# A change to a kernel

A Trainium2 kernel in raw Bass. Each change is traced through the code before it is run; then its result is given, and at the end why.

## The inputs

From the reference program:

~~~python
D_MODEL = 1024
BATCH = 1
SEQ = 256
DEPTH = 1
CHUNK = 64
D_POOL = D_MODEL // 2
POOL_WINDOWS = (2, 4, 8, 16)
POOL_GROUPS = len(POOL_WINDOWS)
POOL_GROUP_DIM = D_POOL // POOL_GROUPS
D_CONV = D_MODEL // 2
CONV_WIDTH = 3
D_IN = D_POOL + 3 * D_CONV + 2 * D_MODEL
N_KEYS = 128
N_EXPERTS = N_KEYS * N_KEYS
PEER_HEADS = 8
PEER_QUERY_DIM = 256
PEER_HALF = PEER_QUERY_DIM // 2
PEER_TOPK = 16
PEER_TOKEN_BLOCK = 128
RMS_EPS = 1e-6
DEPTH_2 = 2
N_A_LAYERS = DEPTH_2 // 2
N_B_LAYERS = DEPTH_2 - N_A_LAYERS
MEM_LEN = 256
MEM_HEADS = 4
MEM_HEAD_DIM = 64
MEM_W = MEM_HEADS * MEM_HEAD_DIM
MIX_W = D_MODEL
MAIN_W = MIX_W - MEM_W
GLA_HEADS = 4
GLA_DV = MAIN_W // GLA_HEADS
GLA_DK = GLA_DV // 2
GLA_RANK = 16
GLA_GATE_NORM = 16.0
GLA_CHUNK = 16
NSA_HEADS = 12
NSA_GROUPS = 4
NSA_HEAD_DIM = MAIN_W // NSA_HEADS
NSA_REP = NSA_HEADS // NSA_GROUPS
CMP_BLOCK = 32
CMP_STRIDE = 16
CMP_HIDDEN = 128
SEL_BLOCK = 64
SEL_TOPK = 16
WINDOW = 512
Q_BLOCK = 64
REL_BUCKETS = 32
def setup_inputs(seed=0):
    out = dict(first_inputs(seed))
    for name, value in second_inputs(seed + 1).items():
        if name != "x":
            out[name + "_2"] = value
    return out
def setup_inputs(seed=0):
    import zlib
    import numpy as np
    out = dict(_drawn_inputs(seed))
    spreads = {}
    factors = {'pool_scale': 3.101,
     'norm_mix_2': 5.157,
     'norm_mem_2': 8.0,
     'norm_ffn_2': 4.96,
     'conv_b_2': 8.0,
     'gla_b_gate_2': 8.0,
     'gla_out_norm_2': 8.0,
     'kv_norm_2': 8.0,
     'cmp_pos_2': 20.031,
     'cmp_b1_2': 200.0,
     'cmp_b2_2': 200.0,
     'final_norm_2': 22.917,
     'rel_bias_2': 3.903}
    for name, (base, spread) in spreads.items():
        noise = np.random.default_rng([zlib.crc32(name.encode()), seed]).standard_normal(out[name].shape)
        drawn = base * np.exp(spread * noise) if base else spread * noise
        out[name] = jnp.asarray(drawn.astype(out[name].dtype))
    for name, factor in factors.items():
        out[name] = (out[name] * factor).astype(out[name].dtype)
    return out
~~~

## The kernel

This version passes the check below. Parts that the changes do not touch are left out, as marked.

~~~python
import concourse.bass as bass
from concourse import mybir
from contextlib import ExitStack
S = 256
D = 1024
KT = D // 128
TT = S // 128
HEADS, TOPK, NKEYS = 8, 16, 128
UNITS = TT * HEADS
NBUF = 8
DEEP = 4
PAIRS = TOPK // 2
RING = 4
SLOT = 24 * 128
FT = 2816 // 128
GH, DK, DV = 4, 96, 192
LEVELS = 9
NC = (S - 32) // 16 + 1
EPS = 1e-6
ACT_, DVE_ = "act", "dve"
# ... lines 21 to 25 left out
SLOT0 = {}
_n = 0
# ... lines 28 to 35 stand in the diff
          ("gla_gate", 2, ACT_), ("gla_qk1", 3, ACT_), ("gla_p0", 2, DVE_), ("gla_v0", 1, ACT_), ("gla_mq", 1, ACT_), ("gla_p1", 2, DVE_),
          ("gla_p2", 2, DVE_), ("gla_v1", 1, ACT_), ("gla_p3", 2, DVE_), ("gla_p4", 2, DVE_), ("gla_v2", 1, ACT_), ("gla_p5", 2, DVE_),
# ... lines 38 to 43 left out
GROUP0, TAKER, TAKEN = {}, [], []
for _name, _c, _e in GROUPS:
    GROUP0[_name] = len(TAKER)
    for _ in range(_c):
        TAKER.append(_e)
        TAKEN.append(TAKER.count(_e))
# ... lines 50 to 56 stand in the diff
        elif _name == "mix":
            USED.append(("group", GROUP0["mix"] + 2 * _s + 2))
# ... lines 59 to 64 left out
        elif _name in ("glalr", "glamq"):
# ... lines 66 to 70 left out
        elif _name == "glag":
            USED.append(("group", GROUP0[f"gla_g{_s}"] + 1))
        else:
# ... lines 74 to 80 stand in the diff
    PRM[_name] = _n
    _n += _w
# ... lines 83 to 89 stand in the diff
class Steps:
    def __init__(self, eng, sem):
        self.eng, self.sem, self.n, self.at = eng, sem, 0, None
    def __call__(self, ins):
        ins.then_inc(self.sem, 1)
        self.n += 1
    def join(self):
        self.eng.wait_ge(self.sem, self.n if self.at is None else self.at + (self.n - self.n0))
# ... lines 98 to 104 left out
def program(nc, a, out):
# ... lines 106 to 109 left out
    with ctx:
        def sb(name, shape, dt=f32):
            return ctx.enter_context(nc.sbuf_tensor(name, shape, dt))
        def sem(name):
            return ctx.enter_context(nc.semaphore(name))
        wring = sb("wring", [128, RING, SLOT])
        xT = sb("xT", [128, KT, S])
        hT = sb("hT", [128, KT, S])
        cst = sb("cst", [128, CST_W])
        prm = sb("prm", [128, PRM_W])
        memk = sb("memk", [128, 2, 2, S])
# ... lines 121 to 126 stand in the diff
        def phase(at=0):
            free["at"] = at
        def take(*shape, rows=128):
            n = 1
            for d in shape:
                n *= d
            o = free["at"]
            free["at"] += n
            assert free["at"] <= AW, free["at"]
            v = arena[0:rows, o:o + n]
            if len(shape) == 2:
                v = v.rearrange("p (a b) -> p a b", b=shape[1])
            if len(shape) == 3:
                v = v.rearrange("p (a b c) -> p a b c", b=shape[1], c=shape[2])
            if len(shape) == 4:
                v = v.rearrange("p (a b c d) -> p a b c d", b=shape[1], c=shape[2], d=shape[3])
            return v
        def C(name, w, rows=128):
            return cst[0:rows, CST[name]:CST[name] + w]
        def P(name, i=0, w=1, rows=128):
            return prm[0:rows, PRM[name] + i:PRM[name] + i + w]
        ident = C("ident", 128)
        phase()
        sq = take(KT, S)
        memT = take(KT, S)
        memn = [take(KT, S), take(KT, S)]
        sqm = take(KT, S)
# ... lines 154 to 161 left out
        zg = take(16, S)
        mixtmp = take(2, 2, S)
# ... lines 164 to 169 stand in the diff
        diag = take(4, 2, 128)
        wk = take(2, 128)
# ... lines 172 to 190 left out
        qTa = arena[:, 0:16 * S].rearrange("p (a b) -> p a b", b=S)
# ... lines 192 to 214 left out
        atts = take(2, 2)
        attr = take(2, 2)
# ... lines 217 to 222 stand in the diff
        fh = take(2, S)
        phase()
        sqE = take(KT, S)
        xn1 = take(KT, S)
        biasT = take(12, S)
        hank = take(12, S)
        biasC = take(2, S, rows=6 * NC)
        kvc = take(4, S)
# ... lines 231 to 253 left out
        w1_at = free["at"]
        w1 = take(2, LH, 128)
# ... lines 256 to 261 stand in the diff
        bank = [ctx.enter_context(nc.psum_tensor(f"bank{b}", [128, 512], f32)) for b in range(4)]
        wide = ctx.enter_context(nc.psum_tensor("wide", [128, 4, 512], f32))
        x_in = [sem("x_in0"), sem("x_in1")]
        prm_in = sem("prm_in")
        loaded = sem("loaded")
        more_in = sem("more_in")
        late = sem("late")
        w_full = [sem(f"w_full{r}") for r in range(RING)]
        group_full = sem("group_full")
        freed = {ACT_: sem("freed_by_act"), DVE_: sem("freed_by_dve")}
        zeroed = sem("zeroed")
        fence = {e: sem(f"fence_{e}") for e in ("pool", "dve")}
# ... lines 274 to 279 stand in the diff
        added = sem("added")
        h2_ready = sem("h2_ready")
        idx_ready, fs_ready, gexp_ready = sem("idx_ready"), sem("fs_ready"), sem("gexp_ready")
        g_full = [sem(f"g_full{b}") for b in range(NBUF)]
        dots, gelu, wts, diags, v_used = sem("dots"), sem("gelu"), sem("wts"), sem("diags"), sem("v_used")
        peer_out = sem("peer_out")
        onehot_in, bias_dram = sem("onehot_in"), sem("bias_dram")
        g_l, g_cs, g_dif, g_exp, g_qk, g_done, g_sq, g_out = [sem(n) for n in (
            "gate_logs", "gate_sums", "gla_to_middle", "gla_decay", "gla_decayed", "gla_summed", "gla_squared", "gla_out")]
        a_s, a_m, a_e, a_p, a_t, a_c, a_o, a_done = [sem(n) for n in (
            "att_scores", "att_max", "att_exp", "att_probs", "att_turned", "att_probsT", "att_sum", "att_out")]
        f_lin, f_conv, f_silu, f_hid, f_down, f_sum = [sem(n) for n in (
# ... lines 292 to 297 left out
        JOBS = [(0, "mem", h, 1) for h in range(4)]
# ... lines 299 to 310 left out
        def _(sp):
            for h in range(2):
# ... lines 313 to 319 stand in the diff
                    if name == "glalr":
                        sp.wait_ge(dots, TOPK * UNITS - 2)
                    if n0 + s >= RING:
                        kind, count = USED[n0 + s - RING]
                        sp.wait_ge(group_full if kind == "group" else f_down, more + count)
                    sp.dma_start(wring[:, (n0 + s) % RING, 0:width], a[name][slot]).then_inc(w_full[(n0 + s) % RING], 16)
# ... lines 326 to 337 stand in the diff
            for n in range(4):
                sp.wait_ge(normed, 8 * 10 + 2 * n + 2)
                sp.dma_start(out[:, 2 * n:2 * n + 2, :], hT[:, 2 * n:2 * n + 2, :]).then_inc(stored, 16)
            sp.wait_ge(stored, 64)
        @block.gpsimd
        def _(pool):
            def gather(u):
                pool.wait_ge(idx_ready, u + 1)
                pool.sem_inc(fence["pool"])
                for r in range(TOPK):
                    n = u * TOPK + r
                    if n >= NBUF:
                        pool.wait_ge(v_used, n - NBUF + 1)
                        pool.sem_inc(fence["pool"])
# ... lines 352 to 362 stand in the diff
            pool.wait_ge(normed, 40)
            pool.dma_start(reset, a["reset"]).then_inc(late, 16)
            pool.dma_start(lvmask, a["lvmask"]).then_inc(late, 16)
            for n in range(LEVELS - 1):
# ... lines 367 to 369 left out
                    pool.wait_ge(g_qk, n - 2)
                c = cs[0 if m <= 8 else 1].rearrange("p h (c j) -> p (h c) j", j=2 * m)
# ... lines 372 to 377 stand in the diff
            for i in range(6):
# ... lines 379 to 389 stand in the diff
            def copy(o, i, scale=1.0, func=ACT.Copy, bias=None):
                kw = {"bias": bias} if bias is not None else {}
                return nc.scalar.activation(o, i, func, scale=scale, **kw)
            def full(stage, i=0):
                act.wait_ge(group_full, GROUP0[stage] + i + 1)
                return bank[(GROUP0[stage] + i) % 4]
            def halves(b, rows=128):
                return b[0:rows, :].rearrange("p (a t) -> p a t", a=2)
            def square(o, i, wait, at):
                for n in range(4):
                    act.wait_ge(wait, at[n])
                    copy(o[:, 2 * n:2 * n + 2, :], i[:, 2 * n:2 * n + 2, :], func=ACT.Square).then_inc(squared, 1)
            def root(stage, i=0, rows=128, n=S):
                b = full(stage, i)[0:rows, 0:n]
                copy(b, b, func=ACT.Sqrt, bias=eps[0:rows]).then_inc(rooted, 1)
            act.preload_act_table(ACT.Sqrt)
            for n in range(4):
                act.wait_ge(x_in[n // 2], 16)
                copy(sq[:, 2 * n:2 * n + 2, :], xT[:, 2 * n:2 * n + 2, :], func=ACT.Square).then_inc(squared, 1)
            act.wait_ge(zeroed, 6)
# ... lines 410 to 424 stand in the diff
                copy(tb[:, 512 * i:512 * i + n], full("bias", i)[0:12, 0:n])\
                    .then_inc(freed[ACT_], 1)
            for i in range(2):
                b = full("poolmap", i)
                for j in range(2):
                    ins = copy(poolT[:, 2 * i + j, :], b[:, j * S:(j + 1) * S], scale=P("pool_scale", 2 * i + j))
                ins.then_inc(freed[ACT_], 1)
# ... lines 432 to 438 stand in the diff
                k = u % DEEP
# ... lines 440 to 442 left out
            def keep_scores(stage, i, t, c):
                u = t * HEADS + 2 * c
                copy(scores[:, u:u + 2, :], halves(full(stage, i))).then_inc(freed[ACT_], 1)
            def memory(i):
                dst = memv[:, i // 2] if i % 2 else memk[:, i // 2]
                copy(dst, halves(full("memkv", i))).then_inc(freed[ACT_], 1)
            def evict(u, p):
# ... lines 450 to 459 left out
                elif u in (3, 4) and p == 2:
# ... lines 461 to 467 stand in the diff
            exps(0)
# ... lines 469 to 499 left out
            def expo(J):
                layer, kind, h, tt = JOBS[J]
                E, _, m, s_, _, _, _ = job_bufs(layer)
                act.wait_ge(a_m, J + 1)
                for j in range(2):
                    src = wide[:, J % 2, j * S:(j + 1) * S]
# ... lines 506 to 510 left out
            def turned(J):
                layer, kind, h, tt = JOBS[J]
# ... lines 513 to 515 left out
            def summed(J):
                layer, kind, h, tt = JOBS[J]
# ... lines 518 to 583 left out
            def ffn(stage, layer):
                steps.join()
# ... lines 586 to 591 stand in the diff
                    wcol = PRM["ffn_w"] + layer * 132
                    bcol = PRM["ffn_b"] + layer * 44
                    for c in range(2):
                        if isinstance(j, int):
                            o = c * FT + j
                            w2_, b_ = prm[:, wcol + 3 * o + 2:wcol + 3 * o + 3], prm[:, bcol + o:bcol + o + 1]
                        else:
                            w2_ = prm[:, bass.ds(j * 3 + (wcol + 3 * c * FT + 2), 1)]
                            b_ = prm[:, bass.ds(j + (bcol + c * FT), 1)]
                        ins = copy(fy[:, k % 2, c, :], b[:, c * S:(c + 1) * S], func=ACT.Identity, scale=w2_, bias=b_)
                    ins.then_inc(f_lin, 1)
                def silu(j, k):
                    act.wait_ge(f_conv, j + (k0 + 1))
                    copy(fsa[:, k % 2, :], fy[:, k % 2, 0, :], func=ACT.Silu).then_inc(f_silu, 1)
                for j in range(2):
                    lin(j, j)
                    silu(j, j)
                with act.Fori(0, (FT - 2) // 4) as i:
                    for s in range(4):
                        lin(i * 4 + (s + 2), s + 2)
                        silu(i * 4 + (s + 2), s + 2)
# ... lines 613 to 615 left out
            ffn("ffn0", 0)
            act.preload_act_table(ACT.Sqrt)
# ... lines 618 to 623 stand in the diff
            for n in range(6):
                copy(biasT[:, 2 * n:2 * n + 2, :], halves(full("flip", n))).then_inc(freed[ACT_], 1)
# ... lines 626 to 695 left out
        def _(dve):
            steps = Steps(dve, sdve)
            V = nc.vector
            def full(stage, i=0):
                dve.wait_ge(group_full, GROUP0[stage] + i + 1)
                return bank[(GROUP0[stage] + i) % 4]
            def halves(b, rows=128):
                return b[0:rows, :].rearrange("p (a t) -> p a t", a=2)
            def norm(stage, src, outs):
                b = full(stage)
                norm.n += 1
                dve.wait_ge(rooted, norm.n)
                steps(V.reciprocal(b[:, 0:S], b[:, 0:S]))
                steps.join()
                for dst, gain, col in outs:
                    for k in range(KT):
                        V.scalar_tensor_tensor(out=dst[:, k, :], in0=src[:, k, :], scalar=P(gain, col + k), in1=b[:, 0:S],
# ... lines 713 to 729 stand in the diff
            for g in range(4):
                dst = zp[1 + g % 2]
# ... lines 732 to 734 left out
                steps(V.tensor_tensor(pooled[:, g, :], dst[:, g, 16:16 + S], invcnt[:, g, :], ALU.mult))
# ... lines 736 to 742 stand in the diff
                steps(V.tensor_scalar(cy[:, t, :], cu[:, t, 2:2 + S], P("conv_w", 3 * t + 2), None, ALU.mult))
# ... lines 744 to 749 left out
            V.tensor_tensor(convT, cy, zc[:, 4:8, :], ALU.mult).then_inc(conv_done, 1)
            dve.wait_ge(freed[ACT_], TAKEN[GROUP0["poolmap"] + 1])
            dve.wait_ge(conv_done, 1)
            for m in range(KT):
# ... lines 754 to 756 left out
                V.tensor_tensor(mixtmp[:, m % 2], halves(b), zg.rearrange("p (g k) t -> p g k t", g=2)[:, :, m, :],
# ... lines 758 to 774 stand in the diff
            def select(u, step):
                k = u % DEEP
                t, h = divmod(u, HEADS)
                src = [scores[:, u, p * NKEYS:(p + 1) * NKEYS] for p in range(2)]
                flat, flat_w = cand.rearrange("p a b -> p (a b)"), cw.rearrange("p a b -> p (a b)")
                oh = [onehot[:, p, :].rearrange("p (k i) -> p k i", k=16) for p in range(2)]
                if step == 0:
                    dve.wait_ge(freed[ACT_], TAKEN[score_group(t, h)])
# ... lines 783 to 836 left out
            def weigh(u):
                k = u % DEEP
                for r in range(TOPK):
# ... lines 840 to 842 left out
                    V.tensor_tensor_reduce(out=G[:, n % NBUF, 0:D], in0=G[:, n % NBUF, 0:D],
                                           in1=wide[:, 0:2, :].rearrange("p a b -> p (a b)"),
                                           scale=1.0, scalar=0.0, op0=ALU.mult, op1=ALU.add,
# ... lines 846 to 914 left out
            def maxi(J):
                layer, kind, h, tt = JOBS[J]
                m = job_bufs(layer)[2]
                dve.wait_ge(a_s, J + 1)
                src = wide[:, J % 2, :].rearrange("p (a s) -> p a s", a=2)
# ... lines 920 to 923 left out
            def probs(J):
                layer, kind, h, tt = JOBS[J]
# ... lines 926 to 958 left out
            for h in range(GH):
                b = full("gla_ms", h // 2)
                if h % 2 == 0:
                    norm.n += 1
                    dve.wait_ge(rooted, norm.n)
# ... lines 964 to 967 left out
                if h % 2:
                    dve.drain().then_inc(freed[DVE_], 1)
            steps.join()
            for h in range(GH):
                dve.wait_ge(freed[ACT_], TAKEN[GROUP0[f"gla_g{h}"]])
                for v in range(2):
                    j = 2 * h + v
# ... lines 975 to 982 stand in the diff
                wcol = PRM["ffn_w"] + layer * 132
                def tile(j, k):
                    dve.wait_ge(f_lin, j + (k0 + 1))
                    b = bank[(g0 + k) % 4]
                    for tap in (1, 0):
                        sh = 2 - tap
                        for c in range(2):
                            if isinstance(j, int):
                                o = wcol + 3 * (c * FT + j) + tap
                                w_ = prm[:, o:o + 1]
                            else:
                                w_ = prm[:, bass.ds(j * 3 + (wcol + 3 * c * FT + tap), 1)]
                            ins = V.scalar_tensor_tensor(out=fy[:, k % 2, c, sh:S], in0=b[:, c * S:c * S + S - sh], scalar=w_,
                                                         in1=fy[:, k % 2, c, sh:S], op0=ALU.mult, op1=ALU.add)
                            if tap == 0 and c == 0:
                                ins.then_inc(f_conv, 1)
                            elif tap == 0 and c == 1:
                                ins.then_inc(freed[DVE_], 1)
                            else:
                                steps(ins)
                        if tap:
                            steps.join()
                    dve.wait_ge(f_silu, j + (k0 + 1))
                    dve.wait_ge(freed[DVE_], j + (d0 + 1))
                    if not isinstance(j, int) or j >= 2 or layer:
                        dve.wait_ge(f_down, j + (k0 - 1))
                    V.tensor_tensor(fh[:, k % 2, :], fsa[:, k % 2, :], fy[:, k % 2, 1, :], ALU.mult).then_inc(f_hid, 1)
                for j in range(2):
                    tile(j, j)
                with dve.Fori(0, (FT - 2) // 4) as i:
                    steps.body(i, 0, 8)
                    for s in range(4):
                        tile(i * 4 + (s + 2), s + 2)
                    steps.left((FT - 2) // 4)
                dve.wait_ge(f_sum, layer + 1)
# ... lines 1018 to 1027 stand in the diff
                for base in range(2):
                    steps(V.tensor_scalar(gcmp[:, t, :].rearrange("p (g r b) -> p g r b", g=2, r=3)[:, :, :, base],
# ... lines 1030 to 1034 left out
            V.tensor_tensor(hb, b[:, 0:136].rearrange("p (k n) -> p k n", k=2)[:, :, 16], P("cmp_b1", 0, 2), ALU.add).then_inc(c_b, 1)
# ... lines 1036 to 1098 left out
                nsa_max(J)
            for J in range(len(NSA)):
# ... lines 1101 to 1108 stand in the diff
        def _(pe):
            MM = nc.tensor.matmul
            def begin(stage, i=0):
                g = GROUP0[stage] + i
                if g >= 4:
                    pe.wait_ge(freed[TAKER[g - 4]], TAKEN[g - 4])
                return bank[g % 4]
            def slot(name, i):
                n = SLOT0[name] + i
                pe.wait_ge(w_full[n % RING], 16 * (n // RING + 1))
                return wring[:, n % RING, :]
            def mean(stage, src, before):
                b = begin(stage)
                for k in range(KT):
                    if k % 2 == 0:
# ... lines 1124 to 1129 stand in the diff
                    for k in range(kt):
                        if norms is not None and m == 0:
                            pe.wait_ge(normed, norms + k + 1)
                        ins = MM(b[0:rows, m * S:(m + 1) * S], w[:, (m * kt + k) * width:(m * kt + k) * width + rows],
                                 src[:, k, :], start=k == 0, stop=k == kt - 1)
                return ins
# ... lines 1136 to 1152 stand in the diff
            for i in range(2):
                n = 512 if i == 0 else 384
# ... lines 1155 to 1164 left out
            for i in range(4):
                w = slot("mix", i)
                for j in range(2):
# ... lines 1168 to 1173 left out
                    done(ins)
            pe.wait_ge(mixed, 8)
# ... lines 1176 to 1184 stand in the diff
                                              hT[:, k, t * 128:(t + 1) * 128], ident)
                ins.then_inc(h2_ready, 1)
# ... lines 1187 to 1235 left out
            def score_head(stage, h, w):
                b = begin(stage)
                for t in range(TT):
                    for j in range(2):
                        hp = 2 * h + j
# ... lines 1241 to 1254 stand in the diff
                b = begin("wqc", i)
                done(project(slot("wqc", i), hT, b))
            w = slot("keysc", 0)
            pe.wait_ge(freed[ACT_], TAKEN[GROUP0["wqc"] + 1])
# ... lines 1259 to 1352 left out
            def values(J):
                layer, kind, h, tt = JOBS[J]
# ... lines 1355 to 1409 left out
            for i in range(4):
                b = begin("wout0", i)
                w = slot("wout0", i)
                for m in range(2):
                    for n, k in enumerate((8, 9, 0, 1, 2, 3, 4, 5, 6, 7)):
# ... lines 1415 to 1417 left out
                        src = gout[:, k, :] if k < 8 else moT[:, k - 8, :]
# ... lines 1419 to 1437 stand in the diff
                    for m in range(KT):
# ... lines 1439 to 1464 stand in the diff
                for k in range(KT):
# ... lines 1466 to 1468 left out
            pe.wait_ge(freed[ACT_], TAKEN[GROUP0["nsamq"]])
# ... lines 1470 to 1477 left out
            for kind in range(2):
                for l in range(LH):
                    v = kvx[:, 0, 2 * kind, l:l + 1]
                    win = bass.AP(v.tensor, v.offset, [list(v.ap[0]), [4 * (S + 16), 2], [S + 16, 2], [16, 17]])
                    ins = MM(b[:, 68 * kind:68 * kind + 68].rearrange("p (b g n) -> p b g n", b=2, g=2), w1[:, kind, l, :], win,
                             start=l == 0, stop=l == LH - 1)
            done(ins)
# ... lines 1485 to 1491 stand in the diff
                for t in range(TT):
# ... lines 1493 to 1538 left out
            def wout1(n, half):
# ... lines 1540 to 1545 left out
                src = naT[:, k, :] if k < 6 else moT1[:, k - 6, :]
# ... lines 1547 to 1603 left out
            for J in range(len(NSA)):
# ... lines 1605 to 1609 left out
                if J in BETWEEN:
                    wout1(*BETWEEN[J])
# ... lines 1612 to 1619 stand in the diff
    t = w.reshape(kt, 128, nt, width).transpose(2, 1, 0, 3).reshape(nt // 2, 2, 128, kt * width)
# ... lines 1621 to 1623 left out
def layout(i):
# ... lines 1625 to 1627 left out
    col = lambda v: v.reshape(-1, 128).T
# ... lines 1629 to 1652 left out
    for l in range(2):
        up, down = i["w_up_2"][l], i["w_down_2"][l]
# ... lines 1655 to 1669 left out
    L["w1"] = i["cmp_w1_2"].reshape(2, 2, 16, 64, 128).transpose(1, 3, 0, 2, 4).reshape(128, 2, 16, 128)
# ... lines 1671 to 1677 stand in the diff
    put("norm_mem", col(i["norm_mem_2"]))
# ... lines 1679 to 1688 left out
    put("cmp_b2k", np.tile(i["cmp_b2_2"][0], 2)[:, None])
    put("cmp_b2v", np.tile(i["cmp_b2_2"][1][None], (6 * NC, 1)))
    put("group_w", i["pool_group_w"][0].transpose(1, 0, 2).reshape(128, 512))
    put("cmp_w2k", np.tile(i["cmp_w2_2"][0], (1, 2)))
# ... lines 1693 to 1695 left out
    L["prm"] = p
# ... lines 1697 to 1702 stand in the diff
    c[:, CST["iota"]:CST["iota"] + 16] = np.arange(16)
# ... lines 1704 to 1724 left out
def kernel(**inputs):
# ... lines 1726 to 1732 left out
    a["rows"] = nc.dram_tensor("rows_dram", (12, 896), f32, kind="Internal").ap()
# ... lines 1734 to 1738 left out
~~~

## The check

Each version is built for the chip and then run in the instruction-level simulator with its race detector on. The run must end, and the outputs must be finite and agree with the reference within bounds. A version can fail by a data race, a semaphore race, a deadlock, NaN or inf, wrong values, a read of memory that it has not written, or a refusal by the build. The simulator fills memory that was never written with NaN and refuses most reads of bytes that still belong to an earlier tile.

## Change 1, to the kernel above

~~~diff
--- before.py
+++ after.py
@@ -28,8 +28,8 @@
 for _name, _c, _w in STREAM:
     SLOT0[_name] = _n
     _n += _c
-GROUPS = [("mean_x", 1, DVE_), ("win", 16, ACT_), ("bias", 2, ACT_), ("poolmap", 2, ACT_), ("mix", 8, DVE_),
-          ("wout", 4, DVE_), ("mean_ffn", 1, DVE_), ("mean_mem", 1, DVE_), ("wqa", 1, ACT_), ("scores_a", 1, ACT_),
+GROUPS = [("mean_x", 1, DVE_), ("wina", 4, ACT_), ("mean_mem", 1, DVE_), ("win", 12, ACT_), ("bias", 2, ACT_), ("poolmap", 2, ACT_), ("mix", 8, DVE_),
+          ("wout", 4, DVE_), ("mean_ffn", 1, DVE_), ("wqa", 1, DVE_), ("scores_a", 1, ACT_),
           ("wqb", 1, ACT_), ("scores_b", 1, ACT_), ("wqc", 2, ACT_), ("scores_c", 2, ACT_), ("wqd", 4, ACT_), ("scores_d", 4, ACT_),
           ("memkv", 4, ACT_),
           ("peer_back", 4, DVE_), ("mean_fin", 1, DVE_), ("mean_mix0", 1, DVE_), ("gla_lr", 1, ACT_), ("gla_qk0", 1, ACT_),
@@ -50,7 +50,9 @@
 USED = []
 for _name, _c, _w in STREAM:
     for _s in range(_c):
-        if _name in ("win", "wqa", "wqb", "wqc", "wqd", "wout", "wout0", "wout1", "memkv", "kvc", "nsamq", "nsagl"):
+        if _name == "win":
+            USED.append(("group", GROUP0["wina"] + _s + 1 if _s < 4 else GROUP0["win"] + _s - 3))
+        elif _name in ("wqa", "wqb", "wqc", "wqd", "wout", "wout0", "wout1", "memkv", "kvc", "nsamq", "nsagl"):
             USED.append(("group", GROUP0[_name] + _s + 1))
         elif _name in ("nsaq", "kvs"):
             USED.append(("group", GROUP0[f"{_name}{_s}"] + 1))
@@ -74,7 +76,7 @@
             USED.append(("down", _s + 1 + (FT if _name == "ffn1" else 0)))
 PRM = {}
 _n = 0
-for _name, _w in [("g_mix", 8), ("g_ffn", 8), ("g_final", 8), ("norm_mix", 16), ("norm_mem", 16), ("norm_ffn", 16),
+for _name, _w in [("g_ffn", 8), ("g_final", 8), ("norm_mix", 16), ("norm_mem", 16), ("norm_ffn", 16),
                   ("kv_norm", 8), ("final_norm", 8), ("pool_scale", 4), ("conv_w", 12), ("ffn_w", 264), ("ffn_b", 88),
                   ("b_gate", 4), ("out_norm", 2), ("cmp_b1", 2), ("cmp_b2k", 1), ("cmp_b2v", 64), ("group_w", 512),
                   ("cmp_w2k", 128), ("cmp_w2v", 64), ("w_gate_up", 384), ("rel", 12)]:
@@ -83,7 +85,7 @@
 PRM_W = _n
 CST = {}
 _n = 0
-for _name, _w in [("ident", 128), ("flip", 128), ("mean_d", 128), ("mean_dv", 128), ("iota", 16), ("seen", 2), ("flips", 6 * NC), ("own", 6)]:
+for _name, _w in [("ident", 128), ("flip", 128), ("mean_d", 128), ("mean_dv", 128), ("iota", 16), ("seen", 2), ("g_mix", 8), ("flips", 6 * NC), ("own", 6)]:
     CST[_name] = _n
     _n += _w
 CST_W = _n
@@ -121,6 +123,7 @@
         memv = sb("memv", [128, 2, TT, 256])
         zero = sb("zero", [128, 512], bf16)
         eps = sb("eps", [128, 1])
+        rstd = sb("rstd", [128, S])
         AW = 31900
         arena = sb("arena", [128, AW])
         free = {"at": 0}
@@ -164,6 +167,7 @@
         onehots = take(896, rows=33)
         tb = take(896, rows=12)
         mT = zc[:, 0:KT, :]
+        xg0 = zg[:, 0:KT, :]
         phase(4 * KT * S)
         scores = take(UNITS, 2 * NKEYS)
         G = take(NBUF, 2 * D)
@@ -217,6 +221,8 @@
         gout = sqC[0:DK]
         phase(AW - KT * S)
         sqF = take(KT, S)
+        phase(KT * S)
+        xgF = take(KT, S)
         phase()
         fy = take(2, 2, S)
         fsa = take(2, S)
@@ -256,6 +262,7 @@
         phase(w1_at)
         nE = take(4, 2, S)
         nP = take(2, 4, 128)
+        xgE = biasT[:, 0:KT, :]
         phase()
         mE = take(2, 2, S)
         mP = take(2, 4, 128)
@@ -274,6 +281,7 @@
         squared = sem("squared")
         rooted = sem("rooted")
         normed = sem("normed")
+        gained, folded, scaled = sem("gained"), sem("squares_folded"), sem("scaled_by_rstd")
         sact, sdve = sem("act_steps"), sem("dve_steps")
         pool_done, conv_done = sem("pool_done"), sem("conv_done")
         mixed = sem("mixed")
@@ -313,7 +321,6 @@
                 sp.dma_start(xT[:, 4 * h:4 * h + 4, :], a["xT"][:, 4 * h:4 * h + 4, :]).then_inc(x_in[h], 16)
                 if h == 0:
                     sp.dma_start(cst[:], a["cst"]).then_inc(loaded, 16)
-            sp.dma_start(prm[:], a["prm"]).then_inc(prm_in, 16)
             for name, slots, width in STREAM:
                 n0 = SLOT0[name]
                 def load(slot, s, more=0):
@@ -326,12 +333,16 @@
                 rounds = (slots - RING) // RING if slots >= 3 * RING else 0
                 for s in range(RING if rounds else 0):
                     load(s, s)
+                    if name == "win" and s == 1:
+                        sp.dma_start(prm[:], a["prm"]).then_inc(prm_in, 16)
                 if name == "win":
                     sp.dma_start(memT, a["memT"]).then_inc(more_in, 16)
                     sp.dma_start(invcnt, a["invcnt"]).then_inc(more_in, 16)
                 if rounds:
-                    with sp.Fori(0, rounds) as i:
-                        for s in range(RING, 2 * RING):
+                    for s in range(RING, 2 * RING):
+                        load(s, s)
+                    with sp.Fori(0, rounds - 1) as i:
+                        for s in range(2 * RING, 3 * RING):
                             load(i * RING + s, s, i * RING)
                 for s in range(RING * (rounds + 1) if rounds else 0, slots):
                     load(s, s)
@@ -352,11 +363,22 @@
                     pool.indirect_dma_start(out=G[:, n % NBUF, :], out_offset=None, in_=a["uv"],
                                             in_offset=bass.IndirectOffsetOnAxis(ap=idx[:, u, r:r + 1], axis=0),
                                             bounds_check=NKEYS * NKEYS - 1, oob_is_err=True).then_inc(g_full[n % NBUF], 16)
+            def fold(sq_, before):
+                for n in range(1, 4):
+                    pool.wait_ge(squared, before + n + 1)
+                    if n > 1:
+                        pool.wait_ge(folded, fold.n)
+                    nc.gpsimd.tensor_tensor(sq_[:, 0:2, :], sq_[:, 0:2, :], sq_[:, 2 * n:2 * n + 2, :], ALU.add).then_inc(folded, 1)
+                    fold.n += 1
+            fold.n = 0
             rows = a["rows"].tensor
             pool.dma_start(onehots, a["onehot"]).then_inc(onehot_in, 16)
+            fold(sq, 0)
+            fold(sqm, 4)
             pool.wait_ge(freed[ACT_], TAKEN[GROUP0["bias"] + 1])
             pool.dma_start(a["rows"], tb).then_inc(bias_dram, 16)
             pool.wait_ge(bias_dram, 16)
+            fold(sq, 8)
             pool.wait_ge(normed, 32)
             for u in range(UNITS):
                 gather(u)
@@ -372,6 +394,7 @@
                 nc.gpsimd.tensor_tensor(dec[n % 3].rearrange("p h (c j) -> p (h c) j", j=2 * m), c,
                                         c[:, :, m - 1:m].broadcast_to([DK, GH * S // (2 * m), 2 * m]), ALU.subtract)\
                     .then_inc(g_dif, 1)
+            fold(sqF, 20)
             pool.wait_ge(added, 12)
             pool.dma_start(w1, a["w1"]).then_inc(late, 16)
             pool.dma_start(hank, bass.AP(rows, 512, [[1, 128], [896, 12], [1, S]])).then_inc(late, 16)
@@ -379,11 +402,13 @@
                 pool.dma_start(biasC[15 * i:15 * i + 15], bass.AP(rows, ((i % 2) * 3 + i // 2) * 896, [[16, NC], [6 * 896, 2], [1, S]]))\
                     .then_inc(late, 16)
             pool.dma_start(kvx.rearrange("p a k t -> p (a k) t")[:, :, S - 16:S + 16], a["pos"]).then_inc(late, 16)
+            fold(sqE, 24)
             pool.wait_ge(freed[ACT_], TAKEN[GROUP0["kvc"] + 1])
             for base in range(2):
                 for half in range(2):
                     pool.dma_start(kvx[64 * half:64 * half + 64, base, :, 0:S - 16],
                                    kvc[64 * base:64 * base + 64, :, 16 * half:16 * half + S - 16]).then_inc(c_moved, 16)
+            fold(sqF, 28)
         @block.scalar
         def _(act):
             steps = Steps(act, sact)
@@ -410,15 +435,19 @@
             root("mean_x")
             square(sqm, memT, more_in, [32] * 4)
             for i in range(8):
-                b = full("win", i)
+                b = full("wina", i) if i < 4 else full("win", i - 4)
+                if i < 2:
+                    act.wait_ge(scaled, i + 1)
                 if i == 0:
                     act.wait_ge(zeroed, 4)
+                if i == 4:
+                    root("mean_mem")
                 dst = zp[0][:, 2 * i:2 * i + 2, 16:16 + S] if i < 2 else zc[:, 2 * i - 4:2 * i - 2, :]
                 copy(dst, halves(b)).then_inc(freed[ACT_], 1)
-            with act.Fori(2, 4) as i:
+            with act.Fori(0, 2) as i:
                 for s in range(4):
-                    act.wait_ge(group_full, i * 4 + (GROUP0["win"] + s + 1))
-                    copy(zg[:, bass.ds(i * 8 + (2 * s - 16), 2), :], halves(bank[(GROUP0["win"] + s) % 4]),
+                    act.wait_ge(group_full, i * 4 + (GROUP0["win"] + s + 5))
+                    copy(zg[:, bass.ds(i * 8 + 2 * s, 2), :], halves(bank[(GROUP0["win"] + s) % 4]),
                          func=ACT.Sigmoid).then_inc(freed[ACT_], 1)
             for i in range(2):
                 n = 512 if i == 0 else 384
@@ -432,7 +461,6 @@
             act.preload_act_table(ACT.Sqrt)
             square(sq, xT, added, [1, 2, 3, 4])
             root("mean_ffn")
-            root("mean_mem")
             def queries(i, b):
                 copy(qTa[:, 2 * i:2 * i + 2, :], halves(b)).then_inc(freed[ACT_], 1)
             def exps(u):
@@ -461,7 +489,6 @@
                     memory(2 * (u - 3) + 1)
             def keep_head(stage, h):
                 copy(scores.rearrange("p (t h) n -> p t h n", t=TT)[:, :, h, :], halves(full(stage))).then_inc(freed[ACT_], 1)
-            queries(0, full("wqa"))
             keep_head("scores_a", 0)
             queries(1, full("wqb"))
             keep_head("scores_b", 1)
@@ -586,6 +613,8 @@
                 g0, k0 = GROUP0[stage], layer * FT
                 def lin(j, k):
                     act.wait_ge(group_full, j + (g0 + 1))
+                    if isinstance(j, int):
+                        act.wait_ge(scaled, 2 + 4 * layer + j + 1)
                     if not isinstance(j, int) or j >= 2 or layer:
                         act.wait_ge(f_hid, j + (k0 - 1))
                     b = bank[(g0 + k) % 4]
@@ -618,6 +647,7 @@
             square(sqE, xT, added, [13, 14, 15, 16])
             root("mean_kv")
             for i in range(2):
+                act.wait_ge(scaled, 4 + i + 1)
                 copy(kvc[:, 2 * i:2 * i + 2, :], halves(full("kvc", i))).then_inc(freed[ACT_], 1)
             copy(nmq, halves(full("nsamq")), scale=0.125).then_inc(freed[ACT_], 1)
             copy(ngl, full("nsagl")[:, 0:72].rearrange("p (t g) -> p t g", t=TT), func=ACT.Sigmoid).then_inc(freed[ACT_], 1)
@@ -713,17 +743,38 @@
                                                op0=ALU.mult, op1=ALU.mult).then_inc(normed, 1)
                 dve.drain().then_inc(freed[DVE_], 1)
             norm.n = 0
+            def gain(dst, src, col, k):
+                V.tensor_scalar(dst[:, k, :], src[:, k, :], col[:, k:k + 1], None, ALU.mult).then_inc(gained, 1)
+            def inverse(stage):
+                b = full(stage)
+                norm.n += 1
+                dve.wait_ge(rooted, norm.n)
+                V.reciprocal(rstd[:], b[:, 0:S]).then_inc(freed[DVE_], 1)
+                dve.wait_ge(freed[DVE_], TAKEN[GROUP0[stage]])
+            def scale(stage, i=0):
+                b = full(stage, i)
+                V.tensor_tensor(halves(b), halves(b), rstd[:].unsqueeze(1).broadcast_to([128, 2, S]), ALU.mult).then_inc(scaled, 1)
+            def finish(dst, src, col):
+                for k in range(KT):
+                    V.scalar_tensor_tensor(out=dst[:, k, :], in0=src[:, k, :], scalar=col[:, k:k + 1], in1=rstd[:],
+                                           op0=ALU.mult, op1=ALU.mult).then_inc(normed, 1)
             V.memset(zero[:], 0.0).then_inc(zeroed, 1)
             for z in zp:
                 V.memset(z[:, :, 0:16], 0.0).then_inc(zeroed, 1)
             V.memset(cu[:, :, 0:2], 0.0).then_inc(zeroed, 1)
             V.memset(eps[:], EPS).then_inc(zeroed, 1)
-            for h in range(2):
-                dve.wait_ge(x_in[h], 16)
             dve.wait_ge(loaded, 16)
+            for k in range(KT):
+                dve.wait_ge(x_in[k // 4], 16)
+                gain(xg0, xT, C("g_mix", 8), k)
+            inverse("mean_x")
+            scale("wina", 0)
+            finish(hT, xT, C("g_mix", 8))
+            scale("wina", 1)
             dve.wait_ge(prm_in, 16)
-            norm("mean_x", xT, [(hT, "g_mix", 0)])
-            dve.wait_ge(freed[ACT_], TAKEN[GROUP0["win"] + 1])
+            dve.wait_ge(more_in, 32)
+            norm("mean_mem", memT, [(memn[0], "norm_mem", 0), (memn[1], "norm_mem", 8)])
+            dve.wait_ge(freed[ACT_], TAKEN[GROUP0["wina"] + 1])
             dve.wait_ge(zeroed, 5)
             dve.wait_ge(more_in, 32)
             src = zp[0]
@@ -736,7 +787,7 @@
                 steps.join()
                 src = dst
             V.tensor_tensor(pooled, pooled, zp[0][:, :, 16:16 + S], ALU.subtract).then_inc(pool_done, 1)
-            dve.wait_ge(freed[ACT_], TAKEN[GROUP0["win"] + 7])
+            dve.wait_ge(freed[ACT_], TAKEN[GROUP0["win"] + 3])
             steps(V.tensor_tensor(cu[:, :, 2:2 + S], zc[:, 0:4, :], zc[:, 8:12, :], ALU.mult))
             steps.join()
             for t in range(4):
@@ -758,17 +809,22 @@
                                 ALU.mult).then_inc(freed[DVE_], 1)
                 dve.wait_ge(freed[DVE_], TAKEN[GROUP0["mix"] + m])
                 V.tensor_tensor(mT[:, m, :], mixtmp[:, m % 2, 0, :], mixtmp[:, m % 2, 1, :], ALU.add).then_inc(mixed, 1)
-            def add_groups(stage):
+            def add_groups(stage, dst, col):
                 for i in range(4):
                     b = full(stage, i)
                     V.tensor_tensor(xT[:, 2 * i:2 * i + 2, :], halves(b), xT[:, 2 * i:2 * i + 2, :], ALU.add)\
                         .then_inc(added, 1)
                     add_groups.n += 1
                     dve.drain().then_inc(freed[DVE_], 1)
+                    dve.wait_ge(added, add_groups.n)
+                    for k in range(2 * i, 2 * i + 2):
+                        gain(dst, xT, col, k)
             add_groups.n = 0
-            add_groups("wout")
-            norm("mean_ffn", xT, [(hT, "g_ffn", 0)])
-            norm("mean_mem", memT, [(memn[0], "norm_mem", 0), (memn[1], "norm_mem", 8)])
+            add_groups("wout", xg0, P("g_ffn", 0, 8))
+            inverse("mean_ffn")
+            V.tensor_tensor(qTa[:, 0:2, :], halves(full("wqa")), rstd[:].unsqueeze(1).broadcast_to([128, 2, S]), ALU.mult)\
+                .then_inc(freed[DVE_], 1)
+            finish(hT, xT, P("g_ffn", 0, 8))
             def join():
                 steps.join()
                 dve.sem_inc(fence["dve"])
@@ -975,8 +1031,11 @@
                     ins = V.scalar_tensor_tensor(out=gout[:, j, :], in0=gout[:, j, :], scalar=P("out_norm", v, rows=DK),
                                                  in1=gg[:, j, :], op0=ALU.mult, op1=ALU.mult)
                 ins.then_inc(g_out, 1)
-            add_groups("wout0")
-            norm("mean_f0", xT, [(hT, "norm_ffn", 0)])
+            add_groups("wout0", xgF, P("norm_ffn", 0, 8))
+            inverse("mean_f0")
+            scale("ffn0", 0)
+            finish(hT, xT, P("norm_ffn", 0, 8))
+            scale("ffn0", 1)
             def ffn(stage, layer):
                 g0, k0 = GROUP0[stage], layer * FT
                 d0 = TAKEN[g0] - 1
@@ -1018,10 +1077,17 @@
                 for n in range(4):
                     V.tensor_tensor(xT[:, 2 * n:2 * n + 2, :], wide[:, n, :].rearrange("p (a t) -> p a t", a=2),
                                     xT[:, 2 * n:2 * n + 2, :], ALU.add).then_inc(added, 1)
-                add_groups.n += 4
-                dve.wait_ge(added, add_groups.n)
+                    add_groups.n += 1
+                    dve.wait_ge(added, add_groups.n)
+                    if layer == 0:
+                        for k in range(2 * n, 2 * n + 2):
+                            gain(xgE, xT, P("kv_norm", 0, 8), k)
             ffn("ffn0", 0)
-            norm("mean_kv", xT, [(hT, "kv_norm", 0), (xn1, "norm_mix", 8)])
+            inverse("mean_kv")
+            scale("kvc", 0)
+            finish(xn1, xT, P("norm_mix", 8, 8))
+            scale("kvc", 1)
+            finish(hT, xT, P("kv_norm", 0, 8))
             steps(V.memset(kcblk, 0.0))
             dve.wait_ge(freed[ACT_], TAKEN[GROUP0["nsagl"]])
             for t in range(TT):
@@ -1101,8 +1167,11 @@
                 nsa_probs(J)
                 if J + 3 < len(NSA):
                     nsa_max(J + 3)
-            add_groups("wout1")
-            norm("mean_f1", xT, [(hT, "norm_ffn", 8)])
+            add_groups("wout1", xgF, P("norm_ffn", 8, 8))
+            inverse("mean_f1")
+            scale("ffn1", 0)
+            finish(hT, xT, P("norm_ffn", 8, 8))
+            scale("ffn1", 1)
             ffn("ffn1", 1)
             norm("mean_out", xT, [(hT, "final_norm", 0)])
         @block.tensor
@@ -1124,6 +1193,21 @@
                         pe.wait_ge(squared, before + k // 2 + 1)
                     ins = MM(b[:, 0:S], C("mean_d", 128), src[:, k, :], start=k == 0, stop=k == KT - 1)
                 ins.then_inc(group_full, 1)
+            def raw(w, src, b, before, mean=None):
+                for k in range(KT):
+                    pe.wait_ge(gained, before + k + 1)
+                    for m in range(2):
+                        ins = MM(b[:, m * S:(m + 1) * S], w[:, (m * KT + k) * 128:(m * KT + k + 1) * 128], src[:, k, :],
+                                 start=k == 0 and m == 0, stop=k == KT - 1 and m == 1)
+                    if k == 5 and mean:
+                        mean_folded(*mean)
+                return ins
+            def mean_folded(stage, src, folds):
+                b = begin(stage)
+                pe.wait_ge(folded, folds)
+                for k in range(2):
+                    ins = MM(b[:, 0:S], C("mean_d", 128), src[:, k, :], start=k == 0, stop=k == 1)
+                ins.then_inc(group_full, 1)
             def project(w, src, b, rows=128, tiles=2, kt=KT, width=None, norms=None):
                 width = width or rows
                 for m in range(tiles):
@@ -1136,17 +1220,21 @@
             def done(ins, stage=None):
                 ins.then_inc(group_full, 1)
             pe.wait_ge(loaded, 16)
-            mean("mean_x", sq, 0)
             for s in range(4):
-                b = begin("win", s)
-                done(project(slot("win", s), hT, b, norms=None if s else 0))
-            with pe.Fori(1, 4) as i:
+                w = slot("win", s)
+                b = begin("wina", s)
+                if s < 2:
+                    done(raw(w, xg0, b, 0, None if s else ("mean_x", sq, 3)))
+                else:
+                    done(project(w, hT, b, norms=0 if s == 2 else None))
+            mean_folded("mean_mem", sqm, 6)
+            with pe.Fori(0, 3) as i:
                 for s in range(4):
                     g = GROUP0["win"] + s
-                    if s < 4:
-                        pe.wait_ge(freed[ACT_], i * 4 + (TAKEN[g] - 4))
+                    if s == 0:
+                        pe.wait_ge(freed[ACT_], i * 4 + TAKEN[GROUP0["wina"] + 1])
                     n = SLOT0["win"] + s
-                    pe.wait_ge(w_full[n % RING], (i + 1) * 16)
+                    pe.wait_ge(w_full[n % RING], i * 16 + 32)
                     done(project(wring[:, n % RING, :], hT, bank[g % 4]))
             pe.wait_ge(prm_in, 16)
             pe.wait_ge(onehot_in, 16)
@@ -1176,9 +1264,6 @@
             for i in range(4):
                 b = begin("wout", i)
                 done(project(slot("wout", i), mT, b))
-            mean("mean_ffn", sq, 8)
-            mean("mean_mem", sqm, 4)
-            pe.wait_ge(normed, 16)
             def token_rows(t):
                 for k in range(KT):
                     ins = nc.tensor.transpose(wide[:, k // 4, (k % 4) * 128:(k % 4 + 1) * 128],
@@ -1241,14 +1326,14 @@
                         ins = MM(b[:, (2 * t + j) * 128:(2 * t + j + 1) * 128], qTa[:, hp, t * 128:(t + 1) * 128],
                                  w[:, hp * 128:(hp + 1) * 128], start=True, stop=True)
                 done(ins)
-            b = begin("wqa")
-            done(project(slot("wqa", 0), hT, b))
-            token_rows(0)
+            w = slot("wqa", 0)
+            done(raw(w, xg0, begin("wqa"), 8, ("mean_ffn", sq, 9)))
             w = slot("keysa", 0)
-            pe.wait_ge(freed[ACT_], TAKEN[GROUP0["wqa"]])
+            pe.wait_ge(freed[DVE_], TAKEN[GROUP0["wqa"]])
             score_head("scores_a", 0, w)
             b = begin("wqb")
-            done(project(slot("wqb", 0), hT, b))
+            done(project(slot("wqb", 0), hT, b, norms=24))
+            token_rows(0)
             pe.wait_ge(freed[ACT_], TAKEN[GROUP0["wqb"]])
             score_head("scores_b", 1, w)
             for i in range(2):
@@ -1419,19 +1504,22 @@
                         o = (m * 10 + k) * 128
                         ins = MM(b[:, m * S:(m + 1) * S], w[0:rows, o:o + 128], src, start=n == 0, stop=n == 9)
                 done(ins)
-            def ffn(stage, layer, norms):
+            def ffn(stage, layer, norms, gains, mean):
                 g0, n0, k0 = GROUP0[stage], SLOT0[stage], layer * FT
                 for n in range(4):
                     MM(wide[:, n, :], zero[:, 0:128], zero[:], start=True, stop=False)
                 d0 = TAKEN[g0] - 1
-                def up(j, k, norms=None):
+                def up(j, k, mean=None):
                     pe.wait_ge(freed[DVE_], j + (d0 - 3))
                     n = n0 + k
                     if isinstance(j, int):
                         pe.wait_ge(w_full[n % RING], 16 * ((n0 + j) // RING + 1))
                     else:
                         pe.wait_ge(w_full[n % RING], up.i * 16 + 16 * (n // RING + 1))
-                    done(project(wring[:, n % RING, :], hT, bank[(g0 + k) % 4], norms=norms))
+                    if isinstance(j, int):
+                        done(raw(wring[:, n % RING, :], xgF, bank[(g0 + k) % 4], gains, mean))
+                    else:
+                        done(project(wring[:, n % RING, :], hT, bank[(g0 + k) % 4]))
                 def down(j, k):
                     pe.wait_ge(f_hid, j + (k0 + 1))
                     w = wring[:, (n0 + k) % RING, :]
@@ -1439,26 +1527,25 @@
                         ins = MM(wide[:, m // 2, (m % 2) * S:(m % 2 + 1) * S], w[:, (16 + m) * 128:(17 + m) * 128],
                                  fh[:, k % 2, :], start=False, stop=False)
                     ins.then_inc(f_down, 1)
-                up(0, 0, norms)
+                up(0, 0, mean)
+                up(1, 1)
+                down(0, 0)
+                pe.wait_ge(normed, norms)
                 with pe.Fori(0, (FT - 2) // 4) as i:
                     up.i = i
                     for s in range(4):
-                        up(i * 4 + (s + 1), s + 1)
-                        down(i * 4 + s, s)
-                up(FT - 1, FT - 1)
-                down(FT - 2, FT - 2)
+                        up(i * 4 + (s + 2), s + 2)
+                        down(i * 4 + (s + 1), s + 1)
                 down(FT - 1, FT - 1)
                 for n in range(4):
                     ins = MM(wide[:, n, :], zero[:, 0:128], zero[:], start=False, stop=True)
                 ins.then_inc(f_sum, 1)
-            mean("mean_f0", sqF, 20)
-            ffn("ffn0", 0, 48)
-            mean("mean_kv", sqE, 24)
+            ffn("ffn0", 0, 56, 16, ("mean_f0", sqF, 12))
             for i in range(2):
-                b = begin("kvc", i)
-                done(project(slot("kvc", i), hT, b, norms=None if i else 56))
+                w = slot("kvc", i)
+                done(raw(w, xgE, begin("kvc", i), 24, None if i else ("mean_kv", sqE, 15)))
             b = begin("nsamq")
-            done(project(slot("nsamq", 0), xn1, b, norms=64))
+            done(project(slot("nsamq", 0), xn1, b, norms=56))
             b = begin("nsagl")
             w = slot("nsagl", 0)
             for t in range(TT):
@@ -1485,7 +1572,7 @@
             def queries1(i):
                 done(project(slot("nsaq", i), xn1, begin(f"nsaq{i}")))
             def keys1(i):
-                done(project(slot("kvs", i), hT, begin(f"kvs{i}")))
+                done(project(slot("kvs", i), hT, begin(f"kvs{i}"), norms=None if i else 64))
             def values1(i):
                 b = begin(f"kvs{i}")
                 w = slot("kvs", i)
@@ -1612,8 +1699,7 @@
             nsa_values(len(NSA) - 1)
             for half in range(2):
                 wout1(KT - 1, half)
-            mean("mean_f1", sqF, 28)
-            ffn("ffn1", 1, 72)
+            ffn("ffn1", 1, 80, 32, ("mean_f1", sqF, 18))
             mean("mean_out", sqF, 32)
 def pack(w, width=128):
     kt, nt = w.shape[0] // 128, w.shape[1] // width
@@ -1671,7 +1757,6 @@
     p = np.zeros((128, PRM_W), f)
     def put(name, v):
         p[0:v.shape[0], PRM[name]:PRM[name] + v.shape[1]] = v
-    put("g_mix", col(i["g_mix"][0]))
     put("g_ffn", col(i["g_ffn"][0]))
     put("g_final", col(i["g_final"]))
     put("norm_mix", col(i["norm_mix_2"]))
@@ -1697,6 +1782,7 @@
     c = np.zeros((128, CST_W), f)
     r = np.arange(128)
     c[r, CST["ident"] + r] = 1
+    c[:, CST["g_mix"]:CST["g_mix"] + 8] = col(i["g_mix"][0])
     c[r, CST["flip"] + 127 - r] = 1
     c[:, CST["mean_d"]:CST["mean_d"] + 128] = 1.0 / D
     c[:, CST["mean_dv"]:CST["mean_dv"] + 128] = 1.0 / DV
~~~

### Trace

1. Hunks in order.
- GROUPS: "win" splits into "wina" (4, ACT) and "win" (12, ACT). "mean_mem" (1, DVE) moves between them, and "wqa" is now taken by DVE.
- USED: the win slots map to the wina and win groups.
- PRM and CST: g_mix moves from `prm` to `cst`.
- New buffers: `rstd`, xg0 (in zg), xgF, and xgE (in biasT). New semaphores: gained, folded, scaled.
- SP: the prm load moves after win slot 1, and one refill round becomes static.
- Pool: `fold` sums squares in place.
- ACT: wina copies, `root("mean_mem")` at i == 4, a zg loop from 0 to 2, and waits on `scaled`.
- DVE: gain, inverse, scale and finish replace several norms.
- PE: raw and mean_folded; the win loop becomes `pe.Fori(0, 3)` with one bank wait at s == 0; wqa, the ffn and kvc use raw; `norms` values change.

2. Group numbers. mean_x is 0, wina is 1 to 4, mean_mem is 5, win is 6 to 17, and bias is 18 and 19. Bank is group mod 4. Groups 1 to 4 have ACT counts 1 to 4, and groups 6 to 17 have ACT counts 5 to 16. mean_x is DVE count 1 and mean_mem is DVE count 2.

3. Ring loads. For win, `rounds` is (16 - 4) // 4 = 3. Slots 0 to 3 load, then 4 to 7 statically, then `sp.Fori(0, rounds - 1)` loads 8 to 11 and 12 to 15. Slot 4 waits USED[0], which is group_full 2. Slot 8 waits USED[4], which is GROUP0["win"] + 1 = 7, and slot 12 adds 4. For the ffn, 22 slots give rounds 4: static to 7, three trips to 19, then 20 and 21. The counts agree with the groups that use the slots.

4. Does `raw` accumulate correctly with two halves open in one bank? Only k == 0, m == 0 has start. The PSUM page of the Trainium skill says that clears the bits of the whole bank on the written quadrants, so m == 1 finds clear bits and overwrites, and later k add. The halves use disjoint columns. mean_folded writes another bank. The sums are sound.

5. Can the opening deadlock? DVE gains xg0 as x_in arrives. PE runs wina 0 up to k == 5, then mean_x needs folded 3, which Pool makes from squared 2 to 4. group_full becomes 1 for mean_x, then 2 for wina 0. ACT roots mean_x, DVE's `inverse` frees it (DVE 1), and `scale("wina", 0)` waits group_full 2. `finish` gives normed 8 and `scale("wina", 1)` gives scaled 2. PE's wina 2 waits normed 1 to 8, and begin of group 4 waits DVE freed 1. ACT's memT squares wait more_in 32, which needs only SP loads. Nothing here is circular. g_mix arrives with `loaded`, which DVE awaits before the first gain.

6. The PE sequence around mean_mem. `mean_folded("mean_mem", sqm, 6)` calls begin for group 5, bank 1: g - 4 = 1, so it waits ACT freed 1. Next is the loop:
`if s == 0:`
`pe.wait_ge(freed[ACT_], i * 4 + TAKEN[GROUP0["wina"] + 1])`.
Each of the four passes writes `bank[g % 4]`.

First trip, i = 0. s = 0 is group 6, bank 2, last held by group 2 with ACT count 2; the wait is 2, which is exact. s = 1 is group 7, bank 3, last held by group 3 (wina 2), which needs ACT 3; no wait is executed. s = 2 is group 8, bank 0, held by group 4, which needs ACT 4; no wait. s = 3 is group 9, bank 1, held by group 5 (mean_mem), which needs DVE freed 2; no wait.

7. Does the weight wait close these? `pe.wait_ge(w_full[n % RING], i * 16 + 32)` for s = 1 needs ring slot 1's second fill. SP issues that load after `group_full` reaches USED[1] = 3, and PE itself raises that count when wina 1 is complete. No freed count enters. For s = 3 the load waits USED[3] = 5, again PE's own count. So w_full orders nothing after ACT's or DVE's reads.

8. Does something else order them? ACT copies wina 2 with `copy(dst, halves(b)).then_inc(freed[ACT_], 1)`, and that increment raises ACT freed to 3, which PE does not require before group 7. ACT freed 2 means only that wina 1's copy is complete. ACT's copy of wina 2 may then be running or waiting while PE has 16 matmuls of group 6 and moves on to bank 3. That is an unordered read and write of one bank.

9. Bank 1 is wider open. ACT reaches `root("mean_mem")` only at i == 4, after the four wina copies; it reads and writes bank 1 in place. DVE then takes the reciprocal of `b[:, 0:S]` in that bank and reads it in 16 scalar_tensor_tensor passes before `dve.drain().then_inc(freed[DVE_], 1)`. PE's group 9 overwrites all 512 columns with start set, with no wait on rooted, normed or DVE freed. The last normed wait on PE before it is 8, from wina 2, which precedes the mean_mem norm. Neither program order nor a semaphore joins the two.

10. Middle and last trips. i = 1 waits ACT 6: group 10 needs 5 and group 11 needs 6, both met. Group 12 needs 7 and group 13 needs 8, both unguarded. i = 2 waits 10: groups 14 and 15 need 9 and 10, which are met; groups 16 and 17 need 11 and 12, which are not. The wait runs one ahead in trips 1 and 2 because mean_mem takes a DVE count, yet it still covers only two passes.

11. The remaining places. wqa is now scaled by DVE, and scores_a waits `freed[DVE_]` at TAKEN of wqa, which matches. normed runs 8, 24 (mean_mem), 32 (ffn finish), so `norms=24` for wqb and Pool's wait of 32 fit. In the ffn, up(0) and up(1) read xgF by gained, with `pe.wait_ge(normed, norms)` before hT is used; each `up` keeps its DVE freed wait. xgE shares biasT: ACT overwrites it with flip after its kvc copies, which wait on PE's raw. `rstd` is rewritten by `inverse` on DVE behind its earlier DVE reads. Fold's adds chain through `folded`. Most of the PE middle is left out and is not judged.

12. Weighing. The missing bank waits in the win loop stand on every schedule as unordered accesses, first at group 7 in bank 3, then group 8, then bank 1 against the mean_mem root and norm. The PSUM page gives a same-bank access by two engines at once as a collision, and the race detector needs only that no order exists. Wrong values in memn could follow, but the race would be met first. Forecast: a data race on PSUM.

Verdict before the run: it fails with a data race (chance of passing: 5 in 100).

### Result

The version failed with a data race.

~~~text
PsumBankConflict: PSUM bank conflict (core 0): PE WRITE(bank3) and the earlier Activation READ(bank3) both use PSUM bank 3, partitions 0-31, and nothing orders them: the earlier instruction is Activation instruction #12 and engine PE is only synchronized with Activation instructions through #11.
Prior Instruction I-1787 : ACT Activation wait:S[group_full]>=4 out=[dt.float32@arena_set+16576:[[31900, 128], [1, 512]]] in=[dt.float32@bank3_set:[[512, 128], [1, 512]], 0, 1, 0] func=ActivationFunctionType.Copy  update:S[freed_by_act]++1
Current Instruction I-6666 :  PE Matmult wait:S[w_full1]>=R[PE_tmp_6646] out=[dt.float32@bank3_set:[[512, 128], [1, 256]]] in=[dt.float32@hT_set:[[2048, 128], [1, 256]], dt.float32@wring_set+3072:[[12288, 128], [1, 128]]] start_tensor_calc=True stop_tensor_calc=False tile_size=(128, 128) tile_position=(0, 0) 
~~~

## Trying a fix

Steps 6 to 10 found this. I-1787, ACT's copy of wina 2 after group_full 4, reads bank3. I-6666, PE's win matmul, overwrites it synchronized only through Activation #11, one short of #12. A repair needs all four banks' last accesses ordered before the new writes, including DVE's for mean_mem before s == 3.

~~~diff
--- before.py
+++ after.py
@@ -1232,6 +1232,7 @@
                 for s in range(4):
                     g = GROUP0["win"] + s
-                    if s == 0:
-                        pe.wait_ge(freed[ACT_], i * 4 + TAKEN[GROUP0["wina"] + 1])
+                    pe.wait_ge(freed[ACT_], i * 4 + TAKEN[GROUP0["wina"] + min(s + 1, 3)])
+                    if s == 3:
+                        pe.wait_ge(freed[DVE_], TAKEN[GROUP0["mean_mem"]])
                     n = SLOT0["win"] + s
                     pe.wait_ge(w_full[n % RING], i * 16 + 32)
~~~

ACT waits become 2, 3, 4, 4, then 6, 7, 8, 8, then 10, 11, 12, 12, which cover every bank's last ACT holder. DVE count 2 covers the mean_mem norm before group 9. The surplus of one names groups PE has already issued, and the norm needs only group 6 through ACT's root, so no deadlock follows. The remaining risk is a second fault in the reordered norms or left-out lines. Chance of passing: 85 in 100.

The patched version passed the check.

The run confirms that the patched loop passes the check; it was not run on a chip. The patch cures the fault. At s = 0 to 2 of trips 1 and 2 it waits one ACT release more than the bank needs. The forecast's "the norm needs only group 6 through ACT's root" is false in its "only": it also waits `prm_in` 16, `more_in` 32 and mean_mem's own group. None of these depends on group 9, so the new wait still closes no cycle. The DVE wait was not run alone.

## Why change 1 failed

The rule is that each group may start in its bank only after the group four before it has been released by its own taker. The earlier kernel kept it with `pe.wait_ge(freed[ACT_], i * 4 + (TAKEN[g] - 4))` on every pass, since `if s < 4` is always true.

A chip is exposed too: the Trainium skill's PSUM page says that simultaneous access by two engines to one bank and quadrant raises `PSUM_COLLISION` and corrupts reads. PE could also overwrite results before they are copied.

The trace in hindsight. The forecast was right, by the right cause. Steps 6 to 8 decided it, and they hold. Steps 6 and 10 also count right: trip waits 2, 6 and 10 leave groups 7, 8 and 9, then 12 and 13, then 16 and 17 short.

The failing run settles bank 3. Bank 0, bank 1 and the later trips were not reported, because the run stopped earlier. The patched version covers them all: its ACT wait follows the pass, and group 9 also waits `freed[DVE_]` for mean_mem. It passed, so the check raised no objection to what step 11 accepted, nor to the omitted PE code that step 11 left unjudged.

To carry over. When a change thins out bank-release waits in an unrolled PE loop or slips a group with another taker into the rotation, list for every pass the group that last held its bank and check that a wait on that taker's count, or another chain of order, puts the taker's last access before the new write. A weight-slot wait gated by PE's own `group_full` does not stand in for it.
